# A change to a kernel

A Trainium2 kernel in raw Bass. Each change is traced through the code before it is run; then its result is given, and at the end why.

## The inputs

From the reference program:

~~~python
D_MODEL = 1024
BATCH = 1
SEQ = 1024
DEPTH = 1
CHUNK = 64
MIX_WIDTH = D_MODEL
CONV_WIDTH = MIX_WIDTH // 2
CONV_KERNEL = 31
HGRN_WIDTH = MIX_WIDTH - CONV_WIDTH
HGRN_HEAD_DIM = 128
HGRN_HEADS = HGRN_WIDTH // HGRN_HEAD_DIM
IN_WIDTH = 2 * CONV_WIDTH + 4 * HGRN_WIDTH
D_FF = -(-8 * D_MODEL // (3 * 256)) * 256
N_MOD = 6
EPS = 1e-6
kernel_name = "hymba_conformer_hgrn2_adaln_block"
_drawn_inputs = setup_inputs
def setup_inputs(seed: int = 0) -> dict:
    key = jax.random.key(seed)
    ks = jax.random.split(key, 20)
    nrm = lambda k, shape, s: jax.random.normal(k, shape, jnp.float32) * s
    gain = lambda k, shape: 1.0 + nrm(k, shape, 0.05)
    return {
        "x": nrm(ks[0], (BATCH, SEQ, D_MODEL), 1.0),
        "c": nrm(ks[1], (BATCH, D_MODEL), 1.0),
        "w_ada": nrm(ks[2], (DEPTH, D_MODEL, N_MOD * D_MODEL), D_MODEL ** -0.5),
        "b_ada": nrm(ks[3], (DEPTH, N_MOD * D_MODEL), 0.02),
        "g_pre_mix": gain(ks[4], (DEPTH, D_MODEL)),
        "g_post_mix": gain(ks[5], (DEPTH, D_MODEL)),
        "w_in": nrm(ks[6], (DEPTH, D_MODEL, IN_WIDTH), D_MODEL ** -0.5),
        "conv_w": nrm(ks[7], (DEPTH, CONV_KERNEL, CONV_WIDTH), CONV_KERNEL ** -0.5),
        "conv_b": nrm(ks[8], (DEPTH, CONV_WIDTH), 0.02),
        "conv_ln_g": gain(ks[9], (DEPTH, CONV_WIDTH)),
        "conv_ln_b": nrm(ks[10], (DEPTH, CONV_WIDTH), 0.02),
        "hgrn_lower_bounds": nrm(ks[11], (DEPTH, HGRN_WIDTH), 0.1),
        "hgrn_norm_g": gain(ks[12], (DEPTH, HGRN_HEAD_DIM)),
        "w_out": nrm(ks[13], (DEPTH, MIX_WIDTH, D_MODEL), MIX_WIDTH ** -0.5),
        "g_pre_ffn": gain(ks[14], (DEPTH, D_MODEL)),
        "g_post_ffn": gain(ks[15], (DEPTH, D_MODEL)),
        "w_ffn_in": nrm(ks[16], (DEPTH, D_MODEL, 2 * D_FF), D_MODEL ** -0.5),
        "w_ffn_out": nrm(ks[17], (DEPTH, D_FF, D_MODEL), D_FF ** -0.5),
    }
def setup_inputs(seed=0):
    import zlib
    import numpy as np
    out = dict(_drawn_inputs(seed))
    spreads = {}
    factors = {'conv_b': 6.503, 'conv_ln_g': 2.985, 'conv_ln_b': 8.0, 'hgrn_norm_g': 3.073}
    for name, (base, spread) in spreads.items():
        noise = np.random.default_rng([zlib.crc32(name.encode()), seed]).standard_normal(out[name].shape)
        drawn = base * np.exp(spread * noise) if base else spread * noise
        out[name] = __import__('jax').numpy.asarray(drawn.astype(out[name].dtype))
    for name, factor in factors.items():
        out[name] = (out[name] * factor).astype(out[name].dtype)
    return out
~~~

## The kernel

This version passes the check below. Parts that the changes do not touch are left out, as marked.

~~~python
from contextlib import ExitStack
import concourse.bass as bass
from concourse import mybir
F32 = mybir.dt.float32
F32R = mybir.dt.float32r
BF16 = mybir.dt.bfloat16
I32 = mybir.dt.int32
ALU = mybir.AluOpType
ACT = mybir.ActivationFunctionType
AX_X = mybir.AxisListType.X
ds = bass.ds
P = 128
D = 1024
S = 1024
KT = D // P
TT = S // P
HALF = 512
HALF_COLUMNS = (slice(0, HALF), slice(HALF, 2 * HALF))
QUARTERS = [slice(n * HALF // 2, (n + 1) * HALF // 2) for n in range(4)]
CHUNK = 64
TAPS = 31
HEADS = 4
CT = 4
FFT = 22
FB = FFT // 2
D_FF = FFT * P
EPS = 1e-6
HALVES = [1, 2, 4, 8, 16, 32, 64]
RAW = 2
WS = 3
N_IN = 6 * 4
N_OUT = KT
ROW_C, ROW_BADA, ROW_GPRE1, ROWS_FIRST, ROW_GPOST1, ROW_GPRE2, ROW_GPOST2 = 0, 8, 56, 64, 64, 72, 80
ROW_CB, ROW_LNG, ROW_LNB, ROW_LB, ROW_NG, ROWS = 88, 92, 96, 100, 104, 105
CONV_KINDS = (("gate", 4), ("val", 0), ("i", 16), ("f", 12), ("q", 8))
CHUNKS = [(kind, t, base + t) for t in range(4) for kind, base in CONV_KINDS] + [("og", t, 20 + t) for t in range(4)]
SLOTS = ["VT", "VT", "DIAG", "DIAG"] + ["S"] * 7 + ["KDT", "KDT", "C", "C", "O", "O", "OT", "OT"]
ACT_SLOTS = ("VT", "KDT", "O", "OT")
PLACES = [1, 1, 4, 4, 7, 10, 13, 16, 19, 22, 25, 28, 28, 30, 30, 33, 34, 39, 39]
PLACES_LAST = [0, 0, 3, 3, 5, 7, 9, 11, 13, 15, 17, 19, 19, 21, 21, 24, 25, 30, 31]
KEYS_FOR = {2: 4, 4: 5, 5: 6, 6: 7, 7: 8, 8: 9, 9: 10}
# ... lines 42 to 55 stand in the diff
F0 = N_IN + N_OUT
PLAIN = [("G", 0), ("U", 0), ("G", 1), ("U", 1)]
# ... lines 58 to 64 left out
OPERAND = [A11, A12, S3, S4, S1, A22, S2]
# ... lines 66 to 83 left out
END_HIGH = [8, 9, WEIGHT_PLACES[FFT - 1]["s1"], 10]
def step_at(e, s):
# ... lines 86 to 91 stand in the diff
    def __init__(self, eng, sem):
        self.eng, self.sem, self.n = eng, sem, 0
    def done(self, instruction):
        instruction.then_inc(self.sem, 1)
        self.n += 1
    def wait(self, behind=0):
        self.eng.wait_ge(self.sem, self.n - behind)
# ... lines 99 to 107 left out
    return sum(SLOTS[m] in kinds for m in range(n))
A_HEAD = slot_count(ACT_SLOTS, len(SLOTS))
D_HEAD = len(SLOTS) - A_HEAD
def build(nc, t_in, out):
    x_d = t_in["x"].rearrange("a (i p) d -> (a p) i d", p=P)
    out_d = out.rearrange("a (i p) d -> (a p) i d", p=P)
    w_ada_d = t_in["w_ada"].rearrange("l (r p) k -> (l p) r k", p=P)
    w_in_d = t_in["w_in"].rearrange("l (kt p) n -> (l p) kt n", p=P)
# ... lines 116 to 120 left out
    with ctx:
        def sem(name):
            return ctx.enter_context(nc.semaphore(name))
        def group(specs):
            made = []
            with ExitStack() as place:
                for name, shape, dt in specs:
                    made.append(place.enter_context(nc.sbuf_tensor(name, shape, dt)))
            return made
        def keep(name, shape, dt=F32):
            return ctx.enter_context(nc.sbuf_tensor(name, shape, dt))
        ident = keep("ident", [P, P])
        ones = keep("ones", [P, P])
        masks, rows_a = group([("masks", [P, len(HALVES), P // 2], F32), ("rows_a", [ROWS, P], F32)])
        ring_m_r, = group([("ring_m_r", [P, HALF], F32R)])
        ring_m = keep("ring_m", [P, HALF])
        keep("ring_m_rest", [P, P // 2])
        rows_b = keep("rows_b", [TAPS * CT, P])
        vec = keep("vec", [P, ROWS])
# ... lines 140 to 145 stand in the diff
        one_less_lb = keep("one_less_lb", [P, HEADS])
        ss = keep("ss", [P, 4, TT])
# ... lines 148 to 154 stand in the diff
        raw = keep("raw", [P, RAW, D])
        w_hi = keep("w_hi", [P, WS, D], F32R)
        w_lo = keep("w_lo", [P, WS, D], F32R)
        ha_hi = keep("ha_hi", [P, 4, S], F32R)
# ... lines 159 to 165 stand in the diff
            ("on", [P, TT, P], F32), ("ot", [P, HEADS, S], F32), ("y4", [P, CT, S], F32), ("og", [P, S], F32),
# ... lines 167 to 172 stand in the diff
        _, early_full = group([("before_early_full", [P, 2 * (N_OUT - WS) + TT + 6, D], F32),
                               ("early_full", [P, 2, 4, HALF], F32)])
        yt, u1, u2a, u2b, s3_raw, t_hi, t_lo, op_hi, op_lo = group([
# ... lines 176 to 178 left out
        _, t_lo_f, _, gate = group([("before_t_lo_f", [P, TT + 2 + 6, D], F32), ("t_lo_f", [P, 3, 4, HALF], F32),
# ... lines 180 to 182 left out
        pair = [ctx.enter_context(nc.psum_tensor(f"pair{i}", [P, S], F32)) for i in range(4)]
        def bank(i):
            return pair[i // 2][:, (i % 2) * HALF:(i % 2 + 1) * HALF]
        consts_ready = sem("consts_ready")
# ... lines 187 to 189 left out
        vec_turned = sem("vec_turned")
        vec_ready = sem("vec_ready")
# ... lines 192 to 201 stand in the diff
        ss_ready = sem("ss_ready")
        xs_ready = sem("xs_ready")
# ... lines 204 to 206 left out
        hi_ready = sem("hi_ready")
        h_ready = sem("h_ready")
        raw_loaded = [sem(f"raw_loaded{i}") for i in range(RAW)]
        w_split = sem("w_split")
        w_used = sem("w_used")
        hi_done = sem("hi_done")
        chunk_evac = sem("chunk_evac")
        u_evac = sem("u_evac")
# ... lines 215 to 234 left out
        tap_done = sem("tap_done")
# ... lines 236 to 239 left out
        dve_self = sem("dve_self")
        pool_self = sem("pool_self")
        p_clear = sem("p_clear")
# ... lines 243 to 282 left out
        out_stored = sem("out_stored")
        def bank_freed(t, n):
# ... lines 285 to 290 stand in the diff
            return bank(6 + (len(SLOTS) * t + n) % 2)
        def chunk_freed(g):
            kind, t, _ = CHUNKS[g]
            if kind == "val":
                return u_evac, t + 1
            return chunk_evac, sum(k != "val" for k, _, _ in CHUNKS[:g + 1])
# ... lines 297 to 311 left out
        def backwards(src, first):
            return at(src, first + P - 1, [[P, 4], [-1, P]])
# ... lines 314 to 363 left out
        def group_bank(g):
            return bank(4 + g % 4)
        passed = sem("passed")
        def apart(eng, *waits):
            for s_, n in waits:
                eng.wait_ge(s_, n)
            eng.sem_inc(passed, 1)
        block = ctx.enter_context(nc.Block())
        @block.sync
        def _(sp):
            def load(g, src, ready):
                if ready is not None:
                    apart(sp, (w_split, ready))
                sp.dma_start(raw[:, g % RAW, :] if src.shape[1] != KT else
# ... lines 378 to 384 stand in the diff
                else:
                    n = g - N_IN
                    load(g, w_out_d[:, OUT_K[n]:OUT_K[n] + 1, :], ready)
            def load_ada(n):
                if n >= 32:
                    return
# ... lines 391 to 414 stand in the diff
                if 0 < g < N_IN + WS - 4:
                    load_chunk(g + 4)
                for n in ada_rows(g):
                    load_ada(n + ADA_RING)
            def load_gain(call, dst):
                sp.dma_start(dst, gg_d[call:call + 1, :].to_broadcast([P, D])).then_inc(gg_loaded, 16)
# ... lines 421 to 506 left out
        def _(pool):
# ... lines 508 to 535 left out
            def split(j, loads, free, to=None, after_ring=False):
                apart(pool, (raw_loaded[j % RAW], loads), *([(w_used, free)] if free is not None else []),
                      *([(ring_free, 1)] if after_ring else []))
                hi, lo = to if to is not None else (w_hi[:, j % WS, :], w_lo[:, j % WS, :])
                src = raw[:, j % RAW, :]
                me.done(pool.tensor_copy(hi, src))
                me.wait()
                pool.tensor_tensor(lo, src, hi, ALU.subtract).then_inc(w_split, 1)
            def low(g):
                pool.wait_ge(hi_done, g - WS + 1)
                for cols in QUARTERS:
# ... lines 547 to 564 stand in the diff
                    if n > 1:
# ... lines 566 to 568 left out
            def mix_head(t):
                pool.wait_ge(act_slots, A_HEAD * (t + 1))
                pool.wait_ge(*chunk_freed(20 + t))
# ... lines 572 to 589 stand in the diff
                    low(g + 2)
                elif g + 2 >= N_IN:
# ... lines 592 to 595 left out
                if 0 <= t < 4 and c < len(LATE_TAPS) - 1:
# ... lines 597 to 603 stand in the diff
                    pool.wait_ge(ring_free, 1)
                src = raw[:, g % RAW, :]
                me.done(pool.tensor_copy(w_hi[:, g % WS, :], src))
                me.wait()
                pool.tensor_tensor(w_lo[:, g % WS, :], src, w_hi[:, g % WS, :], ALU.subtract).then_inc(w_split, 1)
# ... lines 609 to 693 left out
            def split_apart(n):
                g = N_IN + n
                if n >= OUT_HIGH:
                    pool.wait_ge(out_hi, n - OUT_HIGH + 1)
# ... lines 698 to 704 stand in the diff
                split_apart(n)
# ... lines 706 to 726 left out
        def _(act):
# ... lines 728 to 746 left out
            def hi_parts(call, full, groups):
                for g in groups:
# ... lines 749 to 757 left out
                    act.activation(dst, full(g), ACT.Copy).then_inc(hi_ready, 1)
            def squares(tiles):
                for i in tiles:
                    act.wait_ge(x_loaded[i], 16)
                    root_mean_square(x0[:, i, :], w_hi[:, 2, :], i, 0, D).then_inc(ss_ready, 1)
            def full_and_high(g):
# ... lines 764 to 792 stand in the diff
                kind, t, _ = CHUNKS[g]
                src = pair[g % 2][:, :]
# ... lines 795 to 807 stand in the diff
                        act.wait_ge(*slot_done(t - 1, KDT_LAST))
                        act.wait_ge(level, 8 * t)
                    me.done(act.activation(f[:, :], src, ACT.Sigmoid))
                    act.activation(qk[:, 1, :], src, ACT.Sigmoid, scale=-1.0).then_inc(chunk_evac, 1)
                    me.wait()
                    act.activation(f[:, :], f[:, :], ACT.Identity, scale=one_less_lb[:, t:t + 1],
                                   bias=lb_tmp[:, 2, t:t + 1]).then_inc(fk_ready, 1)
# ... lines 815 to 895 left out
            def ln_step(piece):
                if 20 <= piece < 24:
# ... lines 898 to 901 left out
                    if t >= 2:
                        act.wait_ge(ln_added, CT - 1 + t - 1)
                    act.activation(ln_sq[:, t % 2, :], y4[:, t, :], ACT.Square).then_inc(ln_act, 1)
                if piece == 28:
                    act.wait_ge(ln_pe, 2)
                    act.activation(pair[2][:, :], pair[2][:, :], ACT.Ln, scale=1.0 / (CT * P), bias=EPS).then_inc(ln_act, 1)
# ... lines 908 to 916 stand in the diff
                    g = 5 * period + c
# ... lines 918 to 945 left out
            for t in range(CT):
                if t < CT - 1:
                    swish(t + 1)
                act.wait_ge(ln_act, CT + 2 + t + 1)
                mix_high(3 + t, y4[:, t, :])
            act.wait_ge(mix_ready, HEADS)
            mix_high(7, ot[:, 3, :])
# ... lines 953 to 959 stand in the diff
            def x1_norm(i):
                act.wait_ge(tail_done, i + 1)
                root_mean_square(x1[:, i, :], tail_tmp[:, 1, :], i, 3, D).then_inc(x1_ss, 1)
            for i in range(TT):
                act.wait_ge(w_used, N_IN + i + 1)
# ... lines 965 to 1091 left out
        def _(dve):
            me = Tally(dve, dve_self)
            dve.wait_ge(vec_turned, 1)
            dve.tensor_copy(vec[:, 0:ROWS_FIRST], bank(7)[:, 0:ROWS_FIRST]).then_inc(vec_ready, 1)
            dve.wait_ge(vec_ready, 1)
# ... lines 1097 to 1104 stand in the diff
            def lower_bounds():
                dve.wait_ge(cond_ready, 2)
                me.done(dve.reciprocal(lb_tmp[:, 2, :], lb_tmp[:, 1, :]))
                me.wait()
                me.done(dve.tensor_tensor(lb_tmp[:, 3, :], lb_tmp[:, 1, :], lb_tmp[:, 2, :], ALU.mult))
                me.wait()
                me.done(dve.tensor_tensor(lb_tmp[:, 2, :], lb_tmp[:, 3, :], lb_tmp[:, 3, :], ALU.subtract))
                me.wait()
                dve.tensor_scalar(one_less_lb[:, :], lb_tmp[:, 2, :], -1.0, 1.0, ALU.mult, ALU.add).then_inc(vec_ready, 1)
            def normalise(dst, src, col, which):
# ... lines 1115 to 1169 stand in the diff
                    kt, half = turn_group(g)
                    dve.wait_ge(hi_ready, 16 * call + g + 1)
                    cols = slice(half * HALF, (half + 1) * HALF)
                    hi = (ha_hi if kt < 4 else hb_hi)[:, kt % 4, cols]
                    dve.tensor_tensor((ha_lo if kt < 4 else hb_lo)[:, kt % 4, cols], full(g), hi,
                                      ALU.subtract).then_inc(h_ready, 1)
                for g in groups:
                    kt, half = turn_group(g)
                    if g % 2 == 0:
                        dve.wait_ge(turned, 16 * call + g + 1)
                        if g >= 2:
                            dve.wait_ge(h_ready, 16 * call + g - 1)
                        dve.tensor_scalar(full(g), bank(4 * call + g % 4), gs[:, call, kt:kt + 1],
                                          mod[:, 24 * call + kt:24 * call + kt + 1], ALU.mult, ALU.add
                                          ).then_inc(full_ready, 1)
# ... lines 1185 to 1200 stand in the diff
                                  val[:, HALF:S].rearrange("p (i n) -> p i n", n=P), ALU.mult).then_inc(u_evac, 1)
            def tap(n):
# ... lines 1203 to 1212 left out
                else:
                    dve.wait_ge(late_added, LATE_SUMS * (t + 1))
                    i_ = dve.tensor_tensor(dst, dst, late_taps[:, h * HALF:(h + 1) * HALF], ALU.add)
# ... lines 1216 to 1222 stand in the diff
                else:
                    length = U_AT if period < 4 else 12
                    if period == 0 or piece >= length:
                        return
                    done = TAPS_FIRST[period - 1]
                    rest = TAP_STEPS - done
                    early, of = (3 * rest // 7, 5) if period < 4 else (rest // 2, 3)
# ... lines 1230 to 1324 left out
            def split_head(n):
                kt = OUT_K[n]
                dve.wait_ge(hb_free, 1)
                dve.wait_ge(mix_ready, n + 1)
# ... lines 1329 to 1337 stand in the diff
                        dve_slot(period - 1, n)
# ... lines 1339 to 1568 left out
        def _(pe):
# ... lines 1570 to 1584 left out
            def turn_x(g):
                kt, half = GROUPS[g]
                if g >= 4:
                    pe.wait_ge(full0_ready, g - 3)
                for i in range(4):
                    pe.wait_ge(xs_ready, 4 * half + i + 1)
                    i_ = pe.transpose(group_bank(g)[:, i * P:(i + 1) * P], x0[:, 4 * half + i, kt * P:(kt + 1) * P],
                                      ident[:, :])
                i_.then_inc(turned, 1)
            def project_group(g):
                kt, half = GROUPS[g]
                cols = slice(half * HALF, (half + 1) * HALF)
                w = slice(kt * P, (kt + 1) * P)
# ... lines 1598 to 1620 stand in the diff
            def split_product(dst, slot, w_cols, x_hi, x_lo, first, last):
                wh, wl = w_hi[:, slot, w_cols], w_lo[:, slot, w_cols]
                steps = [(wh, x_hi), (wh, x_lo), (wl, x_hi)]
                for s_, (w, x) in enumerate(steps):
                    for half in range(2):
                        cols = slice(half * HALF, (half + 1) * HALF)
                        i_ = pe.matmul(dst[:, cols], w, x[:, cols], start=first and s_ == 0, stop=last and s_ == 2)
                return i_
            def project(dst, slot):
                for kt in range(KT):
                    hi, lo = (ha_hi, ha_lo) if kt < 4 else (hb_hi, hb_lo)
# ... lines 1632 to 1637 stand in the diff
                turns = range(4 * half, 4 * half + 4)
                if len(SLOTS) * t + n >= 2:
                    pe.wait_ge(*(bank_freed(t, n - 2) if n >= 2 else bank_freed(t - 1, n + len(SLOTS) - 2)))
                kind = SLOTS[n]
# ... lines 1642 to 1683 left out
            def ln_step(piece):
# ... lines 1685 to 1687 left out
                if piece == 26:
                    pe.wait_ge(ln_added, 2 * (CT - 1))
                    pe.wait_ge(ln_dve, CT)
                    channel_sums(pair[2], ln_sum_sq[:, :])
            for period in range(5):
# ... lines 1693 to 1702 stand in the diff
                    hi, lo = (ha_hi, ha_lo) if kt < 4 else (hb_hi, hb_lo)
                    i_ = split_product(pair[g % 2], g % WS, slice(kt * P, (kt + 1) * P), hi[:, kt % 4, :],
                                       lo[:, kt % 4, :], n == 0, n == KT - 1)
                    if n == KT - 1:
                        i_.then_inc(w_used, 1)
# ... lines 1708 to 1871 left out
def kernel(**inputs):
# ... lines 1873 to 1881 left out
    for name, shape in _SHAPES:
# ... lines 1883 to 1889 left out
        t_in[name] = nc.dram_tensor(f"in_{name}", a.shape, mybir.dt.from_np(a.dtype), kind="ExternalInput").ap()
# ... lines 1891 to 1894 left out
~~~

## The check

Each version is built for the chip and then run in the instruction-level simulator with its race detector on. The run must end, and the outputs must be finite and agree with the reference within bounds. A version can fail by a data race, a semaphore race, a deadlock, NaN or inf, wrong values, a read of memory that it has not written, or a refusal by the build. The simulator fills memory that was never written with NaN and refuses most reads of bytes that still belong to an earlier tile.

## Change 1, to the kernel above

~~~diff
--- before.py
+++ after.py
@@ -42,14 +42,13 @@
 VT_LAST, S_FIRST, KDT_LAST, C_LAST, O_LAST, OT_LAST = 1, 4, 12, 14, 16, 18
 U_AT = 16
 OUT_HIGH = 5
-ADA_FIRST = 6
 ADA_RING = 2
-POOL_SHIFTS = (2, 4, 6)
-GROUPS = [(kt, half) for kt in range(KT) for half in range(2)]
+SHIFT_TILES = 5
+GROUPS = ([(kt, half) for half in range(2) for kt in range(5)] + [(kt, half) for kt in range(5, KT) for half in range(2)])
 LATE_TAPS = range(27, 31)
 LATE_SUMS = 2 * (len(LATE_TAPS) - 1)
 TAP_STEPS = 2 * (TAPS - len(LATE_TAPS))
-TAPS_FIRST = [42, 35, 35, 42]
+TAPS_FIRST = [30, 34, 35, 42]
 TAPS_EARLY = 11
 VEC_LOADS = 9
 LAST = [4, 5, 6, 7, 0, 1, 2, 3]
@@ -86,6 +85,8 @@
     return STEPS * (e - E0) + s
 def down_at(bk, q):
     return TILES * (7 * bk + q + 1)
+def raw_count(g):
+    return 16 * ((g - WS) // RAW + 1)
 def chunk_at(kind, f):
     return F0 + PLAIN.index((kind, f))
 class Tally:
@@ -140,6 +141,7 @@
         conv_w_col = keep("conv_w_col", [P, TAPS * CT])
         mod = keep("mod", [P, 48])
         sums0 = keep("sums0", [P, 2, KT])
+        first_bias = keep("first_bias", [P, WS])
         gs = keep("gs", [P, 2, KT])
         gg = keep("gg", [P, 2, KT])
         lb_tmp = keep("lb_tmp", [P, 4, HEADS])
@@ -148,7 +150,6 @@
         rs = keep("rs", [P, 4, TT])
         ggb_r, = group([("ggb_r", [P, D], F32R)])
         ggb = keep("ggb", [P, D])
-        full0 = ggb[:, :].rearrange("p (s n) -> p s n", s=2)
         scale_bias = keep("scale_bias", [P, KT])
         raw_r, w_hi_f, w_lo_f = group([("raw_r", [P, RAW, D], F32R), ("w_hi_f", [P, WS, D], F32),
                                        ("w_lo_f", [P, WS, D], F32)])
@@ -159,7 +160,7 @@
         ha_lo = keep("ha_lo", [P, 4, S], F32R)
         hb_hi = keep("hb_hi", [P, 4, S], F32R)
         hb_lo = keep("hb_lo", [P, 4, S], F32R)
-        x0, ada0 = group([("x0", [P, TT, D], F32), ("ada0", [P, ADA_FIRST, 2, D], F32)])
+        x0, ada0 = group([("x0", [P, TT, D], F32), ("ada0", [P, KT + SHIFT_TILES, D], F32)])
         qk, f, tt, vt, v, pmat, kdt, state, on, ot, y4, og, ada, cond, sg, u, masks_late, keys, late_taps, late_next = group([
             ("qk", [P, 2, S], F32), ("f", [P, S], F32), ("tt", [P, S], F32), ("vt", [P, S], F32),
             ("v", [P, TT, P], F32), ("pmat", [P, TT, P], F32), ("kdt", [P, TT, P], F32), ("state", [P, TT, P], F32),
@@ -167,6 +168,9 @@
             ("ada", [P, 2, D], F32), ("cond", [P, D], F32), ("sg", [P, S], F32), ("u", [P, S + TAPS - 1], F32),
             ("masks_late", [P, len(HALVES), P // 2], F32), ("keys", [P, 2, HALF], F32), ("late_taps", [P, S], F32), ("late_next", [P, 2, S], F32)])
         ln_sum_, ln_sum_sq, ln_sq = sg, u[:, 0:S], ada
+        _, first_raw = group([("before_first_raw", [P, 25 * D + TAPS - 1 - D + len(HALVES) * P // 2], F32),
+                              ("first_raw", [P, WS, D], F32)])
+        bias_sum = keys[:, :, 0:WS * P].rearrange("p s (g n) -> p s g n", g=WS)
         wo_hi, wo_lo, x1, xs, tail_tmp = group([
             ("wo_hi", [P, N_OUT - WS, D], F32R), ("wo_lo", [P, N_OUT - WS, D], F32R), ("x1", [P, TT, D], F32),
             ("xs", [P, 4, D], F32), ("tail_tmp", [P, 2, D], F32)])
@@ -192,10 +196,19 @@
         cond_ready = sem("cond_ready")
         x_loaded = [sem(f"x_loaded{i}") for i in range(TT)]
         x1_loaded = [sem(f"x1_loaded{i}") for i in range(4)]
-        ada0_loaded = [sem(f"ada0_loaded{i}") for i in range(2 * KT)]
-        ada0_summed = sem("ada0_summed")
-        shift_product = sem("shift_product")
+        scale_loaded = [sem(f"scale_loaded{i}") for i in range(KT)]
+        shift_loaded = [sem(f"shift_loaded{i}") for i in range(KT)]
+        scale_summed = sem("scale_summed")
         shift_summed = sem("shift_summed")
+        shift_ready = sem("shift_ready")
+        first_raw_loaded = [sem(f"first_raw_loaded{i}") for i in range(2 * WS)]
+        first_split = sem("first_split")
+        first_used = sem("first_used")
+        bias_summed = sem("bias_summed")
+        bias_made = sem("bias_made")
+        bias_ready = sem("bias_ready")
+        again_hi = sem("again_hi")
+        again_ready = sem("again_ready")
         full0_ready = sem("full0_ready")
         mod0_ready = sem("mod0_ready")
         mod_ready = sem("mod_ready")
@@ -285,6 +298,12 @@
             if SLOTS[n] in ACT_SLOTS:
                 return act_slots, A_HEAD * t + slot_count(ACT_SLOTS, n) + 1
             return dve_slots, D_HEAD * t + n - slot_count(ACT_SLOTS, n) + 1
+        def first_tile(kt, half):
+            return x0[:, 4 * half:4 * half + 4, kt * P:(kt + 1) * P]
+        def turns_of(src):
+            return src.rearrange("p (i n) -> p i n", n=P)
+        def shift_tile(kt):
+            return ada0[:, KT + kt if kt < SHIFT_TILES else kt - SHIFT_TILES, :]
         def slot_done(t, n):
             return pe_slots, len(SLOTS) * t + n + 1
         def slot_bank(t, n):
@@ -378,7 +397,7 @@
                              raw[:, g % RAW, :].rearrange("p (kt c) -> p kt c", kt=KT), src
                              ).then_inc(raw_loaded[g % RAW], 16)
             def load_chunk(g):
-                ready = g - 1 if g >= RAW else None
+                ready = g - 1 if g >= WS + RAW else None
                 if g < N_IN:
                     base = CHUNKS[g][2]
                     load(g, w_in_d[:, :, base * P:(base + 1) * P], ready)
@@ -391,24 +410,40 @@
                 if n >= ADA_RING:
                     sp.wait_ge(ada_summed, n - ADA_RING + 1)
                 sp.dma_start(ada[:, n % ADA_RING, :], w_ada_d[:, 2 * KT + n, :]).then_inc(ada_loaded[n % ADA_RING], 16)
-            def load_ada0(kt):
-                if kt >= ADA_FIRST:
-                    sp.wait_ge(mod0_ready, kt - ADA_FIRST + 1)
-                for s_ in range(2):
-                    sp.dma_start(ada0[:, kt % ADA_FIRST, s_, :], w_ada_d[:, (1 - s_) * KT + kt, :]
-                                 ).then_inc(ada0_loaded[2 * kt + s_], 16)
+            def load_scale(kt):
+                sp.dma_start(ada0[:, kt, :], w_ada_d[:, KT + kt, :]).then_inc(scale_loaded[kt], 16)
+            def load_shift(kt):
+                if kt >= SHIFT_TILES:
+                    sp.wait_ge(scale_summed, kt - SHIFT_TILES + 1)
+                sp.dma_start(shift_tile(kt), w_ada_d[:, kt, :]).then_inc(shift_loaded[kt], 16)
+            def load_first(g, q):
+                base, rows = CHUNKS[g][2], slice(4 * q, 4 * q + 4)
+                sp.dma_start(first_raw[:, g, q * HALF:(q + 1) * HALF].rearrange("p (kt c) -> p kt c", kt=4),
+                             w_in_d[:, rows, base * P:(base + 1) * P]).then_inc(first_raw_loaded[2 * g + q], 16)
+            def load_x(i):
+                sp.dma_start(x0[:, i, :], x_d[:, i, :]).then_inc(x_loaded[i], 16)
             sp.dma_start(cond[:, :], t_in["c"].to_broadcast([P, D])).then_inc(c_loaded, 16)
-            load_ada0(0)
-            for i in range(TT):
-                if i == 4:
-                    for g in range(RAW):
-                        load_chunk(g)
-                sp.dma_start(x0[:, i, :], x_d[:, i, :]).then_inc(x_loaded[i], 16)
-            for kt in range(1, KT):
-                load_ada0(kt)
-            for g in range(RAW, 5):
-                load_chunk(g)
-            sp.wait_ge(h_ready, 16)
+            load_scale(0)
+            load_scale(1)
+            for i in range(4):
+                load_x(i)
+            load_first(0, 0)
+            load_first(1, 0)
+            for kt in range(2, 6):
+                load_scale(kt)
+            for i in range(4, TT):
+                load_x(i)
+            load_first(0, 1)
+            load_first(1, 1)
+            load_scale(6)
+            load_scale(7)
+            load_first(2, 0)
+            load_first(2, 1)
+            for kt in range(KT):
+                load_shift(kt)
+            load_chunk(WS)
+            load_chunk(WS + 1)
+            sp.wait_ge(shift_ready, 1)
             for n in range(ADA_RING):
                 load_ada(n)
             for g in range(N_IN):
@@ -547,18 +582,12 @@
                     i_ = pool.tensor_tensor(w_lo[:, g % WS, cols], raw[:, g % RAW, cols], w_hi[:, g % WS, cols], ALU.subtract)
                 i_.then_inc(w_split, 1)
             def split_at(g):
-                split(g, 16 * (g // RAW + 1), None if g < WS else g - WS + 1)
+                split(g, raw_count(g), g - WS + 1)
             def ada_by_cond(n):
                 pool.wait_ge(ada_loaded[n % ADA_RING], 16 * (n // ADA_RING + 1))
                 for cols in QUARTERS:
                     i_ = pool.tensor_tensor(ada[:, n % ADA_RING, cols], ada[:, n % ADA_RING, cols], cond[:, cols], ALU.mult)
                 i_.then_inc(ada_product, 1)
-            def shift_by_cond(kt):
-                pool.wait_ge(ada0_loaded[2 * kt + 1], 16)
-                for cols in QUARTERS:
-                    i_ = pool.tensor_tensor(ada0[:, kt % ADA_FIRST, 1, cols], ada0[:, kt % ADA_FIRST, 1, cols], cond[:, cols],
-                                            ALU.mult)
-                i_.then_inc(shift_product, 1)
             def add_late_tap(t, n):
                 pool.wait_ge(late_product, len(LATE_TAPS) * t + n + 1)
                 for h, cols in enumerate(HALF_COLUMNS):
@@ -572,18 +601,26 @@
                 for cols in QUARTERS:
                     i_ = pool.tensor_tensor(ot[:, t, cols], ot[:, t, cols], og[:, cols], ALU.mult)
                 i_.then_inc(mix_ready, 1)
+            def split_first(g, q):
+                pool.wait_ge(first_raw_loaded[2 * g + q], 16)
+                for cols in QUARTERS[2 * q:2 * q + 2]:
+                    me.done(pool.tensor_copy(w_hi[:, g, cols], first_raw[:, g, cols]))
+                me.wait()
+                for cols in QUARTERS[2 * q:2 * q + 2]:
+                    i_ = pool.tensor_tensor(w_lo[:, g, cols], first_raw[:, g, cols], w_hi[:, g, cols], ALU.subtract)
+                i_.then_inc(w_split if q else first_split, 1)
             mask_late()
-            for g in range(2):
-                split_at(g)
-            pool.wait_ge(cond_ready, 1)
-            for kt in POOL_SHIFTS:
-                shift_by_cond(kt)
+            for q in range(2):
+                for g in range(2):
+                    split_first(g, q)
             pool.wait_ge(ss_ready, TT)
-            split_at(2)
-            pool.wait_ge(h_ready, 16)
+            for q in range(2):
+                split_first(2, q)
+            low(WS)
+            pool.wait_ge(again_ready, KT)
             me.wait()
             pool.memset(pmat[:, :, :], 0.0).then_inc(p_clear, 1)
-            for g in range(N_IN):
+            for g in range(2, N_IN):
                 if g > 20:
                     mix_head(g - 21)
                 if WS <= g + 2 < N_IN:
@@ -597,7 +634,7 @@
                     add_late_tap(t, c + 1)
             split_at(N_IN + 2)
             def split_plain(g):
-                apart(pool, (raw_loaded[g % RAW], 16 * (g // RAW + 1)))
+                apart(pool, (raw_loaded[g % RAW], raw_count(g)))
                 if g >= F0 + WS:
                     pool.wait_ge(w_used, g - WS + 1)
                 else:
@@ -698,7 +735,7 @@
                     pool.tensor_tensor(wo_lo[:, n - WS, :], raw[:, g % RAW, :], wo_hi[:, n - WS, :], ALU.subtract
                                        ).then_inc(w_split, 1)
                     return
-                split(g, 16 * (g // RAW + 1), None, (wo_hi[:, n - WS, :], wo_lo[:, n - WS, :]))
+                split(g, raw_count(g), None, (wo_hi[:, n - WS, :], wo_lo[:, n - WS, :]))
             pool.wait_ge(pe_slots, HEADS * len(SLOTS))
             pool.wait_ge(act_slots, HEADS * A_HEAD)
             for n in range(WS, N_OUT):
@@ -764,29 +801,33 @@
                 kt, half = GROUPS[g]
                 act.wait_ge(turned, g + 1)
                 act.wait_ge(mod0_ready, kt + 1)
-                if g >= 2:
-                    act.wait_ge(h_ready, g - 1)
-                act.activation(full0[:, g % 2, :], group_bank(g), ACT.Identity, scale=gs[:, 0, kt:kt + 1],
-                               bias=mod[:, kt:kt + 1]).then_inc(full0_ready, 1)
+                act.activation(first_tile(kt, half), turns_of(group_bank(g)), ACT.Copy, scale=gs[:, 0, kt:kt + 1]
+                               ).then_inc(full0_ready, 1)
                 act.wait_ge(full0_ready, g + 1)
                 dst = (ha_hi if kt < 4 else hb_hi)[:, kt % 4, half * HALF:(half + 1) * HALF]
-                act.activation(dst, full0[:, g % 2, :], ACT.Copy).then_inc(hi_ready, 1)
-            def shift_sum(kt):
-                act.wait_ge(shift_product, POOL_SHIFTS.index(kt) + 1)
-                src = ada0[:, kt % ADA_FIRST, 1, :]
-                act.activation(src, src, ACT.Copy, accum_out=sums0[:, 1, kt:kt + 1]).then_inc(shift_summed, 1)
-            squares(range(TT))
-            for g in range(16):
-                if g >= 2 and g // 2 in POOL_SHIFTS and g % 2 == 0:
-                    shift_sum(g // 2)
+                act.activation(turns_of(dst), first_tile(kt, half), ACT.Copy).then_inc(hi_ready, 1)
+            def shifted_high(kt):
+                act.wait_ge(shift_ready, 1)
+                if kt < KT - 1:
+                    act.wait_ge(first_used, kt + 1)
+                else:
+                    act.wait_ge(w_used, WS)
+                dst = (ha_hi if kt < 4 else hb_hi)[:, kt % 4, :]
+                act.activation(turns_of(dst), x0[:, :, kt * P:(kt + 1) * P], ACT.Identity, bias=mod[:, kt:kt + 1]
+                               ).then_inc(again_hi, 1)
+            squares(range(4))
+            for g in range(3):
                 full_and_high(g)
-                if g == 1:
-                    act.wait_ge(vec_ready, 2)
-                    act.activation(lb_tmp[:, 1, :], lb_tmp[:, 0, :], ACT.Exp).then_inc(cond_ready, 1)
-                    act.preload_act_table_set("sigmoid_and_others")
-            act.wait_ge(vec_ready, 3)
+            squares(range(4, 6))
+            full_and_high(3)
+            squares(range(6, TT))
+            for g in range(4, 16):
+                full_and_high(g)
+            act.wait_ge(vec_ready, 2)
+            act.activation(lb_tmp[:, 1, :], lb_tmp[:, 0, :], ACT.Exp).then_inc(cond_ready, 1)
+            act.preload_act_table_set("sigmoid_and_others")
             def high(g):
-                act.wait_ge(raw_loaded[g % RAW], 16 * (g // RAW + 1))
+                act.wait_ge(raw_loaded[g % RAW], raw_count(g))
                 act.wait_ge(w_used, g - WS + 1)
                 act.activation(w_hi[:, g % WS, :], raw[:, g % RAW, :], ACT.Copy).then_inc(hi_done, 1)
             def evacuate(g):
@@ -795,13 +836,17 @@
                 if kind == "val":
                     return
                 act.wait_ge(w_used, g + 1)
-                if kind == "gate":
-                    if t:
-                        act.wait_ge(u_evac, t)
+                if g == 0:
+                    act.wait_ge(bias_ready, 1)
+                    act.activation(sg[:, :], src, ACT.Sigmoid, bias=first_bias[:, 0:1]).then_inc(chunk_evac, 1)
+                elif kind == "gate":
+                    act.wait_ge(u_evac, t)
                     act.activation(sg[:, :], src, ACT.Sigmoid).then_inc(chunk_evac, 1)
+                elif g == 2:
+                    act.wait_ge(again_ready, KT)
+                    act.activation(vt[:, :], pair[3][:, :], ACT.Identity, bias=first_bias[:, 2:3]).then_inc(chunk_evac, 1)
                 elif kind == "i":
-                    if t:
-                        act.wait_ge(*slot_done(t - 1, VT_LAST))
+                    act.wait_ge(*slot_done(t - 1, VT_LAST))
                     act.activation(vt[:, :], src, ACT.Copy).then_inc(chunk_evac, 1)
                 elif kind == "f":
                     if t:
@@ -908,9 +953,13 @@
                     act.wait_ge(ln_act, CT + 1)
                     act.activation(pair[2][:, :], pair[2][:, :], ACT.Exp, scale=-0.5).then_inc(ln_act, 1)
                     act.preload_act_table_set("silu_and_others")
-            act.wait_ge(h_ready, 16)
+            high(WS)
+            for kt in range(2):
+                shifted_high(kt)
             evacuate(0)
-            high(WS)
+            for kt in range(2, KT):
+                shifted_high(kt)
+            act.wait_ge(vec_ready, 3)
             for period in range(5):
                 for piece in range(0 if period else 16, 40 if period < 4 else 32):
                     c, k = divmod(piece, KT)
@@ -953,7 +1002,7 @@
             act.wait_ge(pe_slots, HEADS * len(SLOTS))
             for n in range(OUT_HIGH, N_OUT):
                 g = N_IN + n
-                act.wait_ge(raw_loaded[g % RAW], 16 * (g // RAW + 1))
+                act.wait_ge(raw_loaded[g % RAW], raw_count(g))
                 act.activation(wo_hi[:, n - WS, :], raw[:, g % RAW, :], ACT.Copy).then_inc(out_hi, 1)
             def tail_norm(src, junk, i):
                 root_mean_square(src, junk, i, 1, D).then_inc(tail_ss, 1)
@@ -1097,8 +1146,8 @@
             me.done(dve.tensor_scalar(scale_bias[:, :], vec[:, ROW_BADA + KT:ROW_BADA + 2 * KT], 1.0, None, ALU.add))
             def other_vectors():
                 dve.wait_ge(vec_turned, 2)
-                me.done(dve.tensor_copy(vec[:, ROWS_FIRST:ROWS], bank(7)[:, ROWS_FIRST:ROWS]))
-                me.done(dve.tensor_copy(conv_w_col[:, :], bank(7)[:, P:P + TAPS * CT]))
+                me.done(dve.tensor_copy(vec[:, ROWS_FIRST:ROWS], bank(3)[:, ROWS_FIRST:ROWS]))
+                me.done(dve.tensor_copy(conv_w_col[:, :], bank(3)[:, P:P + TAPS * CT]))
                 me.wait()
                 lbv = vec[:, ROW_LB:ROW_LB + HEADS]
                 dve.tensor_tensor(lb_tmp[:, 0, :], lbv, lbv, ALU.subtract).then_inc(vec_ready, 1)
@@ -1115,55 +1164,98 @@
                 me.done(dve.reciprocal(rs[:, which, col:col + 1], rs[:, which, col:col + 1]))
                 me.wait()
                 return dve.tensor_scalar(dst, src, rs[:, which, col:col + 1], None, ALU.mult)
-            def sum_tile(kt, s_):
-                dve.wait_ge(ada0_loaded[2 * kt + s_], 16)
-                src = ada0[:, kt % ADA_FIRST, s_, :]
+            def scale(kt):
+                dve.wait_ge(scale_loaded[kt], 16)
+                src = ada0[:, kt, :]
                 dve.scalar_tensor_tensor(out=src, in0=src, scalar=1.0, in1=cond[:, :], op0=ALU.mult, op1=ALU.mult,
-                                         accum_out=sums0[:, s_, kt:kt + 1]).then_inc(ada0_summed, 1)
-            def scale_shift(kt):
-                done = 2 * (kt + 1) - sum(n <= kt for n in POOL_SHIFTS)
-                dve.wait_ge(ada0_summed, done)
+                                         accum_out=sums0[:, 0, kt:kt + 1]).then_inc(scale_summed, 1)
+            def gain(kt):
+                dve.wait_ge(scale_summed, kt + 1)
                 dve.scalar_tensor_tensor(out=gs[:, 0, kt:kt + 1], in0=sums0[:, 0, kt:kt + 1],
                                          scalar=scale_bias[:, kt:kt + 1], in1=vec[:, ROW_GPRE1 + kt:ROW_GPRE1 + kt + 1],
-                                         op0=ALU.add, op1=ALU.mult)
-                if kt in POOL_SHIFTS:
-                    dve.wait_ge(shift_summed, POOL_SHIFTS.index(kt) + 1)
-                dve.tensor_tensor(mod[:, kt:kt + 1], sums0[:, 1, kt:kt + 1], vec[:, ROW_BADA + kt:ROW_BADA + kt + 1], ALU.add
-                                  ).then_inc(mod0_ready, 1)
-            def sums_of(kt):
-                sum_tile(kt, 0)
-                if kt not in POOL_SHIFTS:
-                    sum_tile(kt, 1)
+                                         op0=ALU.add, op1=ALU.mult).then_inc(mod0_ready, 1)
+            def shift(kt):
+                dve.wait_ge(shift_loaded[kt], 16)
+                src = shift_tile(kt)
+                dve.scalar_tensor_tensor(out=src, in0=src, scalar=1.0, in1=cond[:, :], op0=ALU.mult, op1=ALU.mult,
+                                         accum_out=sums0[:, 1, kt:kt + 1]).then_inc(shift_summed, 1)
+            def first_biases():
+                dve.wait_ge(shift_summed, KT)
+                dve.tensor_tensor(mod[:, 0:KT], sums0[:, 1, :], vec[:, ROW_BADA:ROW_BADA + KT], ALU.add
+                                  ).then_inc(shift_ready, 1)
+                dve.wait_ge(shift_ready, 1)
+                dve.wait_ge(w_split, WS)
+                for kt in range(KT):
+                    src, dst = first_raw[:, :, kt * P:(kt + 1) * P], bias_sum[:, kt % 2, :, :]
+                    if kt < 2:
+                        me.done(dve.tensor_scalar(dst, src, mod[:, kt:kt + 1], None, ALU.mult))
+                    else:
+                        me.wait(behind=1)
+                        me.done(dve.scalar_tensor_tensor(out=dst, in0=src, scalar=mod[:, kt:kt + 1], in1=dst, op0=ALU.mult,
+                                                         op1=ALU.add))
+                me.wait()
+                dve.tensor_tensor(bias_sum[:, 0, :, :], bias_sum[:, 0, :, :], bias_sum[:, 1, :, :], ALU.add
+                                  ).then_inc(bias_summed, 1)
             def low_half(g):
                 kt, half = GROUPS[g]
                 dve.wait_ge(hi_ready, g + 1)
                 cols = slice(half * HALF, (half + 1) * HALF)
                 hi, lo = (ha_hi, ha_lo) if kt < 4 else (hb_hi, hb_lo)
-                dve.tensor_tensor(lo[:, kt % 4, cols], full0[:, g % 2, :], hi[:, kt % 4, cols], ALU.subtract
-                                  ).then_inc(h_ready, 1)
+                dve.tensor_tensor(turns_of(lo[:, kt % 4, cols]), first_tile(kt, half), turns_of(hi[:, kt % 4, cols]),
+                                  ALU.subtract).then_inc(h_ready, 1)
+            def shifted_low(kt):
+                hi, lo = (ha_hi, ha_lo) if kt < 4 else (hb_hi, hb_lo)
+                dve.wait_ge(again_hi, kt + 1)
+                dve.scalar_tensor_tensor(out=turns_of(lo[:, kt % 4, :]), in0=x0[:, :, kt * P:(kt + 1) * P],
+                                         scalar=mod[:, kt:kt + 1], in1=turns_of(hi[:, kt % 4, :]), op0=ALU.add,
+                                         op1=ALU.subtract).then_inc(again_ready, 1)
             def normalise_x(i):
                 dve.wait_ge(ss_ready, i + 1)
                 normalise(x0[:, i, :], x0[:, i, :], i, 0).then_inc(xs_ready, 1)
             dve.wait_ge(consts_ready, 2)
             dve.wait_ge(cond_ready, 1)
-            sum_tile(0, 0)
-            sum_tile(0, 1)
+            scale(0)
+            scale(1)
+            gain(0)
+            gain(1)
+            other_vectors()
             for i in range(4):
                 normalise_x(i)
-            scale_shift(0)
+            scale(2)
+            gain(2)
+            low_half(0)
+            scale(3)
+            low_half(1)
+            gain(3)
+            low_half(2)
+            scale(4)
+            gain(4)
             normalise_x(4)
-            other_vectors()
-            for i in range(5, TT):
-                normalise_x(i)
-            for kt in range(KT):
-                if kt + 1 < KT:
-                    sum_tile(kt + 1, 0)
-                low_half(2 * kt)
-                if kt + 1 < KT:
-                    if kt + 1 not in POOL_SHIFTS:
-                        sum_tile(kt + 1, 1)
-                    scale_shift(kt + 1)
-                low_half(2 * kt + 1)
+            normalise_x(5)
+            low_half(3)
+            scale(5)
+            gain(5)
+            normalise_x(6)
+            normalise_x(7)
+            low_half(4)
+            scale(6)
+            gain(6)
+            low_half(5)
+            low_half(6)
+            scale(7)
+            gain(7)
+            low_half(7)
+            for g in range(8, 16):
+                low_half(g)
+                shift(g - 8)
+            first_biases()
+            shifted_low(0)
+            shifted_low(1)
+            dve.memset(u[:, 0:TAPS - 1], 0.0)
+            dve.wait_ge(bias_made, 1)
+            dve.tensor_copy(first_bias[:, :], bank(4)[:, 0:WS]).then_inc(bias_ready, 1)
+            shifted_low(2)
+            shifted_low(3)
             lower_bounds()
             def modulate(call, full, groups):
                 def lo(g):
@@ -1185,16 +1277,18 @@
                     if g > groups[0]:
                         lo(g - 1)
                 lo(groups[-1])
-            dve.wait_ge(h_ready, 16)
-            me.done(dve.memset(u[:, 0:TAPS - 1], 0.0))
-            me.wait()
-            dve.wait_ge(consts_ready, 3)
-            dve.wait_ge(p_clear, 1)
+            def gated_first():
+                dve.wait_ge(*chunk_freed(0))
+                dve.wait_ge(w_used, 2)
+                val, by = pair[1], first_bias[:, 1:2]
+                dve.scalar_tensor_tensor(out=u[:, TAPS - 1:TAPS - 1 + HALF], in0=val[:, 0:HALF], scalar=by, in1=sg[:, 0:HALF],
+                                         op0=ALU.add, op1=ALU.mult)
+                dve.scalar_tensor_tensor(out=backwards(u[:, :], TAPS - 1 + HALF), in0=turns_of(val[:, HALF:S]), scalar=by,
+                                         in1=turns_of(sg[:, HALF:S]), op0=ALU.add, op1=ALU.mult).then_inc(u_evac, 1)
             def gated(t):
                 dve.wait_ge(*chunk_freed(5 * t))
                 dve.wait_ge(w_used, 5 * t + 2)
-                if t:
-                    dve.wait_ge(tap_done, TAP_STEPS * t)
+                dve.wait_ge(tap_done, TAP_STEPS * t)
                 val = pair[(5 * t + 1) % 2]
                 dve.tensor_tensor(u[:, TAPS - 1:TAPS - 1 + HALF], sg[:, 0:HALF], val[:, 0:HALF], ALU.mult)
                 dve.tensor_tensor(backwards(u[:, :], TAPS - 1 + HALF), sg[:, HALF:S].rearrange("p (i n) -> p i n", n=P),
@@ -1216,7 +1310,7 @@
                 i_.then_inc(tap_done, 1)
             def taps(period, piece):
                 if period < 4 and piece > U_AT:
-                    early, per = (TAPS_EARLY, TAPS_FIRST[period]) if period else (18, TAPS_FIRST[0])
+                    early, per = TAPS_EARLY, TAPS_FIRST[period]
                     a, b = (min(x, 10) * early // 10 + max(x - 10, 0) * (per - early) // 13
                             for x in (piece - U_AT - 1, piece - U_AT))
                     base = TAP_STEPS * period
@@ -1329,9 +1423,15 @@
                 me.done(dve.tensor_copy(hb_hi[:, kt % 4, :], ot[:, n, :]))
                 me.wait()
                 dve.tensor_tensor(hb_lo[:, kt % 4, :], ot[:, n, :], hb_hi[:, kt % 4, :], ALU.subtract).then_inc(mix_lo, 1)
+            gated_first()
+            for kt in range(4, KT):
+                shifted_low(kt)
             for period in range(5):
+                if period == 1:
+                    dve.wait_ge(consts_ready, 3)
+                    dve.wait_ge(p_clear, 1)
                 for piece in range(0 if period else 16, 40 if period < 4 else 32):
-                    if period < 4 and piece == U_AT:
+                    if 0 < period < 4 and piece == U_AT:
                         gated(period)
                     taps(period, piece)
                     for n in slots_at(period, piece):
@@ -1598,23 +1698,29 @@
                 hi, lo = (ha_hi, ha_lo) if kt < 4 else (hb_hi, hb_lo)
                 pe.wait_ge(h_ready, g + 1)
                 for n in range(2):
-                    if g == 0:
+                    if kt == 0:
+                        pe.wait_ge(first_split, n + 1)
+                    if kt == 4:
                         pe.wait_ge(w_split, n + 1)
                     for s_, (a, b) in enumerate([(w_hi, hi), (w_hi, lo), (w_lo, hi)]):
                         i_ = pe.matmul(pair[n][:, cols], a[:, n, w], b[:, kt % 4, cols], start=kt == 0 and s_ == 0,
                                        stop=kt == KT - 1 and s_ == 2)
                     if g == 2 * KT - 1:
                         i_.then_inc(w_used, 1)
-            turn_x(0)
             pe.wait_ge(vec_loaded, 16 * VEC_LOADS)
             pe.wait_ge(vec_ready, 1)
-            pe.transpose(bank(7)[:, 0:ROWS], rows_a[:, :], ident[0:ROWS, 0:ROWS])
-            pe.transpose(bank(7)[:, P:P + TAPS * CT], rows_b[:, :], ident[0:TAPS * CT, 0:TAPS * CT]).then_inc(vec_turned, 1)
-            turn_x(1)
-            turn_x(2)
+            pe.transpose(bank(3)[:, 0:ROWS], rows_a[:, :], ident[0:ROWS, 0:ROWS])
+            pe.transpose(bank(3)[:, P:P + TAPS * CT], rows_b[:, :], ident[0:TAPS * CT, 0:TAPS * CT]).then_inc(vec_turned, 1)
+            for g in range(4):
+                turn_x(g)
+            project_group(0)
+            turn_x(4)
+            for g in range(1, 4):
+                project_group(g)
             pe.wait_ge(vec_ready, 2)
-            turn_x(3)
-            for g in range(16):
+            for g in range(5, 8):
+                turn_x(g)
+            for g in range(4, 16):
                 project_group(g)
                 if g + 4 < 16:
                     turn_x(g + 4)
@@ -1632,6 +1738,19 @@
                     i_ = split_product(dst, slot, slice(kt * P, (kt + 1) * P), hi[:, kt % 4, :], lo[:, kt % 4, :],
                                        kt == 0, kt == KT - 1)
                 return i_
+            def first_columns():
+                pe.wait_ge(bias_summed, 1)
+                for g in range(WS):
+                    i_ = pe.matmul(bank(4)[:, g:g + 1], bias_sum[:, 0, g, :], ones[:, 0:1], start=True, stop=True)
+                i_.then_inc(bias_made, 1)
+            def project_first():
+                pe.wait_ge(w_split, WS)
+                for kt in range(KT):
+                    hi, lo = (ha_hi, ha_lo) if kt < 4 else (hb_hi, hb_lo)
+                    split_product(pair[3], 2, slice(kt * P, (kt + 1) * P), hi[:, kt % 4, :], lo[:, kt % 4, :],
+                                  kt == 0, kt == KT - 1).then_inc(first_used if kt < KT - 1 else w_used, 1)
+                    if kt == 4:
+                        first_columns()
             def pe_slot(t, n):
                 half = [m for m in range(len(SLOTS)) if SLOTS[m] == SLOTS[n]].index(n)
                 dst = slot_bank(t, n)
@@ -1693,10 +1812,15 @@
                 for piece in range(0 if period else 16, 40 if period < 4 else 32):
                     c, kt = divmod(piece, KT)
                     g = 5 * period + c
+                    if g == 2:
+                        if kt == 0:
+                            project_first()
+                        continue
                     if kt == 0:
                         pe.wait_ge(w_split, g + 1)
-                        if g >= 2:
-                            pe.wait_ge(*chunk_freed(g - 2))
+                        pe.wait_ge(*chunk_freed(g - 2))
+                    if g == WS:
+                        pe.wait_ge(again_ready, kt + 1)
                     n = kt
                     if g == N_IN - 1:
                         kt = (kt + 4) % KT
~~~

### Trace

1. The hunks in order.
   - Constants: `ADA_FIRST` and `POOL_SHIFTS` go, `SHIFT_TILES = 5` comes. `GROUPS` is reordered to half 0 kt 0..4, half 1 kt 0..4, then kt 5..7 by half. `TAPS_FIRST[0]` goes from 42 to 30.
   - `raw_count(g) = 16*((g-3)//2+1)`.
   - SBUF: `first_bias` added, `full0` removed, `ada0` goes from 6x2 to 13 rows of D, `first_raw` and `bias_sum` are aliases.
   - Semaphores: per-tile scale and shift loads, `first_*`, `bias_*`, `again_*`.
   - SP: new load order. Pool: `split_first`, main loop starts at 2.
   - ACT: scaled tiles written back into `x0`, `shifted_high`, biased evacuations of chunks 0 and 2.
   - DVE: `scale`, `gain`, `shift`, `first_biases`, `shifted_low`, `gated_first`.
   - PE: vector transposes move from bank 7 to bank 3, `project_first` into pair 3, `first_columns` into bank 4.

2. Algebra. Chunks 0, 1 and 2 use h without shift, with bias = sum over kt and p of w*shift. `first_biases` multiplies `first_raw[:, g, kt*128:...]` by `mod[:, kt]`, sums over kt, and `first_columns` forms bias_sum^T times ones[:,0:1], a column per chunk. Chunk 0 gets `bias=first_bias[:,0:1]`, chunk 1 `scalar=by`, chunk 2 column 2. Chunks 3 onward use shifted h. The values agree.

3. Raw counts. g=3 uses slot 1, count 16*(0+1)=16. g=4 uses slot 0, count 16*(1//2+1)=16. g=5 uses slot 1, 16*(2//2+1)=32. g=6 uses slot 0, 32. Chunks 0..2 never touch `raw`, so the counts match. `load_chunk` waits `w_split >= g-1` for g>=5: loading 5 needs split of chunk 3, which is `w_split` 4 = g-1. Correct. SP issues 3 and 4 beforehand; then `if 0 < g < N_IN+WS-4: load_chunk(g+4)` starts with 5. Good.

4. `w_split` order. Pool emits q=0 of g 0,1 on `first_split`, q=1 on `w_split` 1,2, then chunk 2 gives `first_split` 3 and `w_split` 3, then `low(WS)` gives 4. PE waits `first_split >= n+1` at kt 0 and `w_split >= n+1` at kt 4. Group order within half 0 is kt 0..4, so kt 4 comes first in g=4; half 1 later; kt 5..7 later still. The q=0 half holds kt 0..3 columns. Covered.
   Pool loop from g=2: `low(g+2)` handles 4 onward, or `split_at` in an omitted branch. The old loop from g=0 did g+2=2 (not >= WS), then 3 at g=1. The new range drops g=0,1: their other printed work is `mix_head` (g>20) and late taps with t computed in omitted lines; with a guard `0 <= t < 4`, g=0,1 likely do not belong. Closed as far as the print shows.

5. Does `low(WS)` write `w_lo` slot 0 safely? It waits `hi_done >= 1`. `high(3)` waits `raw_loaded[1] >= 16` and `w_used >= 1`. In `project_group`, `i_.then_inc(w_used,1)` fires at g=15, n=0 after chunk 0's last matmul, so slot 0 is free.

6. PSUM during start. `group_bank(g)=bank(4+g%4)`; vector transposes write bank 3 = `pair[1]` upper half. `project_group` half 1 writes pair 1 upper half, first at g=5. Half 0 writes pair 1 lower half, bank 2. `other_vectors` reads bank 3 and its `vec_ready` reaches 2; PE waits `vec_ready >= 2` before `turn_x(5)`, ahead of `project_group(5)`. The last increment comes after `me.wait()` on both copies. Safe. The initial bank 7 copy is covered by the `vec_ready >= 1` wait.

7. `turn_x(g)` for g>=4 waits `full0_ready >= g-3`. That counter is incremented twice? `full_and_high` increments `full0_ready` once, and `hi_ready` once. Bank of g-4 was read by the first activation g-4, count g-3. Good.

8. x0 in place: `first_tile(kt,half)` overwrites the columns after `turned >= g+1`, so PE has read all four tiles. Squares and `normalise_x` read and write whole x0 rows: half 0 rows 0..3 only and all normalised before transposing, because `xs_ready` is waited. `squares` reads x0[i] on ACT before. Disjoint for rows 4..7.

9. Deadlock check on early order. ACT: squares 0..3, groups 0,1,2 (half 0, kt 0,1,2), squares 4,5, group 3, squares 6,7, groups 4... DVE: scale/gain 0,1, other_vectors, normalise 0..3, scale 2, gain 2, low 0, scale 3, low 1, gain 3, low 2, scale 4, gain 4, normalise 4,5 (ss 5,6 after group 2). low(3) needs group 3, needing gain 3. Normalise 6,7 need squares 6,7, behind group 3. low(4): `mod0_ready >= 5`, gain 4 done; turn 4 needs `full0_ready >= 1`. Groups 5..9 have kt 0..4. low(7) closes, groups 10+ use kt 5,6,7 with gains done. PE: turn 0..3, project 0 needs `h_ready >= 1` and `first_split` 2. Then project 1..3, `vec_ready` 2, turns 5..7 need `xs_ready` 8 and `full0_ready` 2..4. DVE reaches normalise 7 after low(3), independent of those turns. No cycle.
   other_vectors needs `vec_turned >= 2`: the printed PE code has one increment on the second transpose, the earlier one for the first vector transpose sits in omitted lines, which DVE's first wait `vec_turned,1` implies. Consistent.

10. Loads: `shift_tile(kt)`: kt<5 rows 8..12, kt 5..7 rows 0..2. Row 0 reuse waits `scale_summed >= kt-4`, 1..3. Correct. `ada0` then ends at x0 8 + 13 = 21 rows of D, 84 KiB. The aliases in the second group: qk 2, f, tt, vt, v, pmat, kdt, state, on (9 rows through S-sized blocks: qk 2, f 3, tt 4, vt 5, v 6, pmat 7, kdt 8, state 9, on 10), ot 14, y4 18, og 19, ada 21, cond 22, sg 23, u 24 plus 30, masks_late 448, keys 1, late_taps 1, late_next 2.
    `before_first_raw` = 25D + 30 - D + 448 = 24D + 478, which is exactly the start of `keys`: through u 24D+30, masks_late +448. So `first_raw` (3D) begins at `keys`, yet `bias_sum` is also in `keys`.

11. Does `bias_sum` overwrite `first_raw` while it is read? `keys` is [2,512], 1 D in size. The name `first_raw[:, 0, :]` is then the very bytes of `keys`, floats 0..1023 there. `bias_sum[:, 0]` is floats 0..383 and `bias_sum[:, 1]` is floats 512..895. Both groups are placed alike, after the closing of each `ExitStack`, and alignment does not separate them: u ends at byte 98424, rounded to 32 gives 98432, plus 1792 is 100224; the filler's 100216 rounds to 100224 too.
    - kt=0 reads floats 0..127 of each chunk and writes floats 0..383, so it replaces chunk 0's columns for kt 0, 1 and 2.
    - kt=1 takes the branch `if kt < 2`, which has no `me.wait`. Its source for chunk 0 is floats 128..255, just written by kt=0 with the product for chunk 1.
    - kt=2 has `me.wait(behind=1)`, which orders it after kt=0, but reads floats 256..383, overwritten too. kt=4 reads floats 512..639, overwritten by kt=1.

12. Is the kt=0 to kt=1 read-after-write ordered by the Vector queue? The Trainium skill's VectorE page states that the DRAIN does not make a same-engine read-after-write safe and that a semaphore is needed. `me.done` increments `dve_self`, but no wait stands between the two instructions. Nothing orders them. The preceding `dve.wait_ge(w_split, WS)` only protects Pool's reads of `first_raw`.

13. Remaining places, briefly. `project_first` writes pair 3 (banks 6, 7) after group transposes are read, through `h_ready`. `first_columns` writes bank 4 after `bias_summed`. `shifted_high(kt)` waits `first_used >= kt+1`, or `w_used >= 3` for kt 7, so PE is done with that tile before it is overwritten. `first_bias` is written by DVE before `bias_ready`. ACT waits for it before evacuating chunk 0, and the later chunk 2 evacuation is behind that on ACT. `gated_first` has two later DVE instructions between the copy and its own read, with ACT's `chunk_freed(0)` behind `bias_ready`.

14. The deciding point is the filler `25 * D + TAPS - 1 - D + ...`, which places `first_raw` on `keys` and so on `bias_sum`. The overlap holds on every schedule. It gives wrong bias for chunk 0 if run in order, but the unordered write by kt=0 and read by kt=1 is met earlier, in the race detector, before any output is compared. The forecast is a data race, with wrong values as the second reading.

Verdict before the run: it fails with a data race (chance of passing: 5 in 100).

### Result

The version failed with a data race.

~~~text
RaceCondition: Single-core race (core 0)
READ(first_raw) without proper synchronization with prior op WRITE(keys) which is DVE instruction #63, but this READ is only synchronized with DVE instructions through #62.
Prior Instruction I-4127 : DVE TensorScalarPtr wait:S[w_split]>=3 out=[dt.float32@keys_set:[[1024, 128], [1, 384]]] in=[dt.float32@first_raw_set:[[3072, 128], [1024, 3], [1, 128]], dt.float32@mod_set:[[48, 128], [1, 1]]] op0=AluOpType.mult reverse0=False op1=AluOpType.bypass reverse1=False apply_transpose=False is_tensor_scalar_addr=False is_scalar_tensor_tensor=False is_tensor_tensor_scan=False negate_second_output=False  update:S[dve_self]++1
Current Instruction I-4128 : DVE TensorScalarPtr out=[dt.float32@keys_set+512:[[1024, 128], [1, 384]]] in=[dt.float32@first_raw_set+128:[[3072, 128], [1024, 3], [1, 128]], dt.float32@mod_set+1:[[48, 128], [1, 1]]] op0=AluOpType.mult reverse0=False op1=AluOpType.bypass reverse1=False apply_transpose=False is_tensor_scalar_addr=False is_scalar_tensor_tensor=False is_tensor_tensor_scan=False negate_second_output=False  update:S[dve_self]++1
~~~

## Trying a fix

Steps 10 to 12 and 14 found it: I-4127 writes `keys` floats 0..383, and I-4128 reads `first_raw` from float 128 with no wait between. The filler's `- D` is the fault. Without it `first_raw` fills the 3D of `late_taps` and `late_next` exactly, clear of `keys`.

~~~diff
--- before.py
+++ after.py
@@ -169,5 +169,5 @@
             ("masks_late", [P, len(HALVES), P // 2], F32), ("keys", [P, 2, HALF], F32), ("late_taps", [P, S], F32), ("late_next", [P, 2, S], F32)])
         ln_sum_, ln_sum_sq, ln_sq = sg, u[:, 0:S], ada
-        _, first_raw = group([("before_first_raw", [P, 25 * D + TAPS - 1 - D + len(HALVES) * P // 2], F32),
+        _, first_raw = group([("before_first_raw", [P, 25 * D + TAPS - 1 + len(HALVES) * P // 2], F32),
                               ("first_raw", [P, WS, D], F32)])
         bias_sum = keys[:, :, 0:WS * P].rearrange("p s (g n) -> p s g n", g=WS)
~~~

`first_raw` now starts at 25D + 478 floats, where `keys` ends, and ends with `late_next`, so the space total should not grow. `bias_sum` no longer touches its source, and the two products write disjoint halves. The new risk is an early write of `late_taps` or `late_next`; their writers are left out, but likely follow `u_evac`, which comes after `first_biases`. A startup fault that the race hid is the remaining risk. Chance of passing: 92 in 100.

The patched version passed the check.

The pass confirms that dropping `- D` cures the fault: the product loop no longer writes into its own source. It adds no wait and gives up nothing of the change. The forecast's order for the writers of `late_taps` and `late_next` rested on left-out lines; the simulator met no fault there, though the patched version was not run on a chip. No other printed place shows the same slip.

## Why change 1 failed

A same-engine read-after-write on the Vector engine needs a wait or an explicit drain; by the Trainium skill's VectorE page, the DRAIN after each op does not make it safe. Before the change there was no `first_raw` and no product loop writing into `keys`, so nothing there needed one. On a chip the fault is harmful even in order: kt=2 waits for kt=0 by `me.wait(behind=1)` and still reads its output in place of the weights, so chunk 0's bias is wrong.

The trace in hindsight. Step 11 decided it, with the offsets of step 10 and the missing wait of step 12. Step 10's "9 rows" is false: the nine names from `qk` to `on` take 10 D, as its own list ends. Step 12's "only protects Pool's reads" is false: Pool waits for `first_raw_loaded` before its splits, so `w_split` also orders the loads before this read. Step 13's "two later DVE instructions" is false: two from `shifted_low` and four from `lower_bounds` make six. Steps 4 and 9 rested partly on left-out lines; the pass of the patched version shows no fault there in the simulator. The wrong values of step 14 were not seen in a run, since the race stopped the check first.

To carry over. When a new buffer is placed by a filler over tensors of an earlier group, add up the offsets of both groups and check that the loop reading the buffer does not write its result into bytes of it that the loop has yet to read.
